# A change to a kernel

A Trainium2 kernel in Tile. Each change is traced through the code before it is run; then its result is given, and at the end why.

## The inputs

From the reference program:

~~~python
D_MODEL = 1024
BATCH = 1
SEQ = 2048
DEPTH = 1
DEC_BATCH = 8
DEC_SEQ = 8
PAST_LEN = 4096
PAGE_SIZE = 128
HEAD_DIM = 64
D_ATTN = D_MODEL // 2
D_RWKV = D_MODEL - D_ATTN
N_HEADS = D_ATTN // HEAD_DIM
N_KV_HEADS = 2
GQA_GROUP = N_HEADS // N_KV_HEADS
D_KV = N_KV_HEADS * HEAD_DIM
WINDOW = 128
BLOCK = 128
ROPE_THETA = 10000.0
RWKV_HEADS = D_RWKV // HEAD_DIM
D_DECAY_LORA = 32
D_A_LORA = 32
D_GATE_LORA = 96
D_SHIFT = 3 * D_RWKV + D_DECAY_LORA + D_A_LORA + D_GATE_LORA
D_IN = D_ATTN + 2 * D_KV + D_SHIFT
D_FF = 2816
CONV_W = 3
RMS_EPS = 1e-6
GN_EPS = 64e-5
NEG_INF = -1e30
kernel_name = "hymba_swa_sink_rwkv7_convffn_step"
_drawn_inputs = setup_inputs
def setup_inputs(seed: int = 0) -> dict:
    key = jax.random.key(seed)
    ks = jax.random.split(key, 32)
    nrm = lambda i, shape, s: jax.random.normal(ks[i], shape, jnp.float32) * s
    unif = lambda i, shape, lo, hi: jax.random.uniform(ks[i], shape, jnp.float32, lo, hi)
    L = DEPTH
    return {
        "x_prompt": nrm(0, (BATCH, SEQ, D_MODEL), 1.0),
        "x_sample": nrm(1, (DEC_BATCH, DEC_SEQ, D_MODEL), 1.0),
        "cache_k_win": nrm(2, (L, DEC_BATCH, WINDOW, N_KV_HEADS, HEAD_DIM), 1.0),
        "cache_v_win": nrm(3, (L, DEC_BATCH, WINDOW, N_KV_HEADS, HEAD_DIM), 1.0),
        "state_shift": nrm(4, (L, DEC_BATCH, D_SHIFT), 1.0),
        "state_wkv": nrm(5, (L, DEC_BATCH, RWKV_HEADS, HEAD_DIM, HEAD_DIM), 0.3),
        "state_conv": nrm(6, (L, DEC_BATCH, CONV_W - 1, D_FF), 1.0),
        "g_pre_mix": 1.0 + nrm(7, (L, D_MODEL), 0.05),
        "w_in": nrm(8, (L, D_MODEL, D_IN), D_MODEL ** -0.5),
        "attn_sinks": nrm(9, (L, N_HEADS), 0.5),
        "mu_shift": unif(10, (L, D_SHIFT), 0.0, 1.0),
        "w0": unif(11, (L, D_RWKV), -1.5, 1.5),
        "w_decay_up": nrm(12, (L, D_DECAY_LORA, D_RWKV), 0.1),
        "a0": nrm(13, (L, D_RWKV), 0.1),
        "w_a_up": nrm(14, (L, D_A_LORA, D_RWKV), 0.1),
        "w_g_up": nrm(15, (L, D_GATE_LORA, D_RWKV), D_GATE_LORA ** -0.5),
        "k_k": 0.85 + nrm(16, (L, D_RWKV), 0.05),
        "k_a": 1.0 + nrm(17, (L, D_RWKV), 0.05),
        "r_k": nrm(18, (L, RWKV_HEADS, HEAD_DIM), 0.1),
        "gn_w": 1.0 + nrm(19, (L, D_RWKV), 0.05),
        "gn_b": nrm(20, (L, D_RWKV), 0.01),
        "w_out": nrm(21, (L, D_MODEL, D_MODEL), D_MODEL ** -0.5),
        "g_post_mix": 1.0 + nrm(22, (L, D_MODEL), 0.05),
        "g_pre_ffn": 1.0 + nrm(23, (L, D_MODEL), 0.05),
        "w_ffn_in": nrm(24, (L, D_MODEL, 2 * D_FF), D_MODEL ** -0.5),
        "conv_w": nrm(25, (L, CONV_W, D_FF), CONV_W ** -0.5),
        "conv_b": nrm(26, (L, D_FF), 0.01),
        "w_ffn_out": nrm(27, (L, D_FF, D_MODEL), D_FF ** -0.5),
        "g_post_ffn": 1.0 + nrm(28, (L, D_MODEL), 0.05),
    }
def setup_inputs(seed=0):
    import zlib
    import numpy as np
    out = dict(_drawn_inputs(seed))
    spreads = {}
    factors = {'attn_sinks': 8.0, 'k_k': 4.585, 'gn_b': 7.68, 'conv_b': 8.0}
    for name, (base, spread) in spreads.items():
        noise = np.random.default_rng([zlib.crc32(name.encode()), seed]).standard_normal(out[name].shape)
        drawn = base * np.exp(spread * noise) if base else spread * noise
        out[name] = __import__('jax').numpy.asarray(drawn.astype(out[name].dtype))
    for name, factor in factors.items():
        out[name] = (out[name] * factor).astype(out[name].dtype)
    return out
~~~

## The kernel

This version passes the check below. Parts that the changes do not touch are left out, as marked.

~~~python
import math
from contextlib import ExitStack
import numpy as np
import concourse.bass as bass
import concourse.tile as tile
from concourse import mybir
F32 = mybir.dt.float32
F32R = mybir.dt.float32r
I32 = mybir.dt.int32
AF = mybir.ActivationFunctionType
ALU = mybir.AluOpType
AX = mybir.AxisListType
PSUM = bass.MemoryType.PSUM
DRAM = bass.MemoryType.DRAM
D = 1024
KT = 8
HD = 64
NH = 8
WIN = 128
DB = 8
DS = 8
NS = DB * DS
FF = 2816
NF = FF // 128
DSH = 1696
RMS_EPS = 1e-6
GN_EPS = 64e-5
T = 256
CH = 64
NC_ = T // CH
TW = T + NS
NB = T // 128
CDEC = math.exp(-0.5)
NEG = -1e30
UW, GW = 288, 512 + NS
XB, WB, XT = 10, 7, 3
V_MU, V_W0, V_A0, V_KK, V_KA, V_RK, V_GW, V_GB, V_GPRE = 0, 14, 18, 22, 26, 30, 34, 38, 42
NV = 50
def newton(v, out, src, scale, eps, tmp):
    x, t = tmp
    v.tensor_scalar(out=x, in0=src, scalar1=scale, scalar2=eps, op0=ALU.mult, op1=ALU.add)
    v.tensor_scalar(out=out.bitcast(I32), in0=x.bitcast(I32), scalar1=1, scalar2=None, op0=ALU.arith_shift_right)
    v.tensor_scalar(out=out.bitcast(I32), in0=out.bitcast(I32), scalar1=-1.0, scalar2=float(0x5F3759DF), op0=ALU.mult, op1=ALU.add)
    for _ in range(3):
        v.tensor_tensor(out=t, in0=out, in1=out, op=ALU.mult)
        v.scalar_tensor_tensor(out=t, in0=t, scalar=-0.5, in1=x, op0=ALU.mult, op1=ALU.mult)
        v.scalar_tensor_tensor(out=out, in0=t, scalar=1.5, in1=out, op0=ALU.add, op1=ALU.mult)
def rsqrt(nc, pool, out, src, scale, eps, n, p, tag="nr"):
    newton(nc.vector, out, src, scale, eps, [pool.tile([128, 8], F32, tag=tag, name=f"nr{i}", bufs=2)[:p, :n] for i in range(2)])
def units(n):
    m = (n + UW - 1) // UW
    return [(i * (n // m), n // m) for i in range(m)]
class Seg:
    BUFS = {"k": 4}
    SHARED = {"v", "bv", "e", "arbk"}
    def __init__(self, c0, n, nb, nl, cl, sfx, scanm, prev, nxt):
        self.c0, self.n, self.nb, self.nl, self.cl, self.sfx = c0, n, nb, nl, cl, sfx
        self.scanm, self.prev, self.next = scanm, prev, nxt
class Mixer:
    def __init__(self, tc, nc, a, seq, oT, pools):
        self.tc, self.nc, self.a, self.seq, self.oT = tc, nc, a, seq, oT
        self.cp, self.sp, self.pp, self.dp = pools
        self.ip = self.sp
        self.gps = ExitStack()
        self.gp = self.gps.enter_context(tc.tile_pool(name="gp", bufs=2))
        self.banks = {}
        self.k_prev = None
        self.v_prev = None
        self.consts()
    def t2(self, name, w=512, p=128, dt=F32, tag="t2", bufs=None):
        t = self.sp.tile([128, w], dt, tag=tag, name=name, **({"bufs": bufs} if bufs else {}))
        return t if p == 128 else t[:p]
    def b4(self, shape, name, tag):
        return self.sp.tile(shape, F32, tag=tag, name=name, bufs={"G": 4, "s": 2, "Gs": 1, "st": 4, "um": 1}[tag])
    def ps(self, name, tag="wk"):
        tag = self.banks.get(tag, tag)
        return self.pp.tile([128, 512], F32, tag=tag, name=name, bufs={"gm": 2, "in": 1, "at": 2, "wk": 2, "py": 1}[tag])
    def rsqrt(self, out, src, scale, eps, n, p=128, tag="nr"):
        rsqrt(self.nc, self.sp, out, src, scale, eps, n, p, tag)
    def consts(self):
        nc, cp, a = self.nc, self.cp, self.a
        for n, shape in (("vec", [128, NV]), ("ident", [128, 128]), ("ones", [128, 128])):
            t = cp.tile(shape, F32, name=n)
# ... lines 84 to 87 left out
        self.omu = cp.tile([128, 14], F32, name="omu")
        v.tensor_scalar(out=self.omu, in0=vec[:, V_MU:V_MU + 14], scalar1=-1.0, scalar2=1.0, op0=ALU.mult, op1=ALU.add)
        self.hw0 = cp.tile([128, 4], F32, name="hw0")
        v.tensor_scalar(out=self.hw0, in0=vec[:, V_W0:V_W0 + 4], scalar1=0.5, scalar2=None, op0=ALU.mult)
        self.ha0 = cp.tile([128, 4], F32, name="ha0")
        v.tensor_scalar(out=self.ha0, in0=vec[:, V_A0:V_A0 + 4], scalar1=0.5, scalar2=None, op0=ALU.mult)
        self.hka = cp.tile([128, 4], F32, name="hka")
        v.tensor_scalar(out=self.hka, in0=vec[:, V_KA:V_KA + 4], scalar1=0.5, scalar2=None, op0=ALU.mult)
        self.oka = cp.tile([128, 4], F32, name="oka")
        v.tensor_scalar(out=self.oka, in0=vec[:, V_KA:V_KA + 4], scalar1=-0.5, scalar2=1.0, op0=ALU.mult, op1=ALU.add)
        self.scanm = cp.tile([128, TW], F32, name="scanm")
# ... lines 99 to 101 left out
        self.carry = cp.tile([128, 14, 1], F32, name="carry")
        nc.gpsimd.memset(self.carry, 0.0)
        self.nshift = cp.tile([128, 14, 8], F32, name="nshift")
        nc.gpsimd.memset(self.nshift, 0.0)
        self.S = []
        for i in range(2):
            s = cp.tile([128, 4, 128], F32, name=f"S{i}")
            nc.vector.memset(s, 0.0)
            self.S.append(s)
        self.si = 0
    def more_consts(self):
        nc, cp, a = self.nc, self.cp, self.a
        for n, shape in (("sel", [128, 32]), ("blockones", [128, 128]),
                         ("wkmask", [128, 128]), ("amask", [128, 256]), ("sink", [128, 8]), ("g_up", [96, 512]),
                         ("smask", [128, 128]), ("samask", [128, 160]), ("ssink", [128, 2]), ("sshift", [128, 14, 8])):
            t = cp.tile(shape, F32, name=n)
            nc.sync.dma_start(out=t, in_=a[n])
            setattr(self, n, t)
    def stacks(self):
# ... lines 121 to 126 left out
        for j in range(2):
            w = cp.tile([96, 512], F32R, name=f"lw{j}")
# ... lines 129 to 131 left out
            nc.vector.tensor_tensor(out=w[64:96], in0=raw[q], in1=w[q].bitcast(F32), op=ALU.subtract)
            self.lw.append(w)
        raw = self.t2("sraw", tag="pT", bufs=2)[0:8]
        nc.sync.dma_start(out=raw, in_=a["sel2"])
        self.sel2 = cp.tile([40, 512], F32R, name="sel2")
        self.d2 = cp.tile([40, TW], F32R, name="d2")
# ... lines 138 to 141 left out
    def stack(self, t, s, j):
        nc = self.nc
        x = self.sp.tile([96, s.n], F32R, tag=f"ls{j}" + s.sfx, name="ls", bufs=1)
        q, o = slice(32 * j, 32 * j + 32), slice(32 - 32 * j, 64 - 32 * j)
        nc.scalar.copy(out=x[q], in_=t[q])
        nc.vector.tensor_copy(out=x[64:96], in_=t[q])
        nc.vector.tensor_tensor(out=x[o], in0=t[q], in1=x[q].bitcast(F32), op=ALU.subtract)
        return x
    def vcol(self, base, i, p=128):
        return self.vec[:p, base + i:base + i + 1]
    def prep_x(self, t0, n, c0):
# ... lines 153 to 155 left out
        ss = sp.tile([128, 4], F32, tag="ss", name="ss", bufs=2)
        w = min(n, 128)
        for i in range(nt):
            for h in range(2):
                xt = self.t2("xt", tag="pT", bufs=2)
                nc.sync.dma_start(out=xt[:w], in_=a["x"][t0 + 128 * i:t0 + 128 * i + w, 512 * h:512 * h + 512])
                nc.scalar.activation(out=xt[:w], in_=xt[:w], func=AF.Square, accum_out=ss[:w, 2 * h + i:2 * h + i + 1])
        nc.vector.tensor_tensor(out=ss[:w, :nt], in0=ss[:w, :nt], in1=ss[:w, 2:2 + nt], op=ALU.add)
        rs = sp.tile([128, 4], F32, tag="rs", name="rs", bufs=2)
        self.rsqrt(rs[:w, :nt], ss[:w, :nt], 1.0 / D, RMS_EPS, nt, w)
        pb = self.ps("rb_ps", "in")
        for i in range(nt):
            dg = sp.tile([128, 128], F32, tag="dg", name="dg", bufs=1)
# ... lines 169 to 172 left out
        for k in range(KT):
            xr = self.t2("xr", w=T, tag="e", bufs=6)
            nc.sync.dma_start(out=xr[:, :n], in_=a["xT"][:, k, t0:t0 + n])
            nc.vector.scalar_tensor_tensor(out=xr[:, :n], in0=xr[:, :n], scalar=self.vcol(V_GPRE, k), in1=rb[:, :n],
                                           op0=ALU.mult, op1=ALU.mult)
            nc.scalar.copy(out=xhi[:, k, c0:c0 + n], in_=xr[:, :n])
            nc.vector.tensor_tensor(out=xlo[:, k, c0:c0 + n], in0=xr[:, :n], in1=xhi[:, k, c0:c0 + n].bitcast(F32), op=ALU.subtract)
    def gemm(self, src, m):
# ... lines 181 to 184 left out
        for k0 in (0, KT // 2):
            w = gp.tile([128, KT // 2, 128], F32, tag="w", name="w", bufs=3)
            nc.sync.dma_start(out=w[:, :, :m], in_=src[:, k0:k0 + KT // 2, :])
            wh = gp.tile([128, KT // 2, 128], F32R, tag="wh", name="wh", bufs=3)
            nc.scalar.copy(out=wh[:, :, :m], in_=w[:, :, :m])
            wl = gp.tile([128, KT // 2, 128], F32R, tag="wl", name="wl", bufs=3)
            nc.gpsimd.tensor_tensor(out=wl[:, :, :m], in0=w[:, :, :m], in1=wh[:, :, :m].bitcast(F32), op=ALU.subtract)
            halves.append((k0, wh, wl))
        ps = self.ps("gm", "gm")
        for k0, wh, wl in halves:
# ... lines 195 to 197 left out
        for k0, wh, wl in halves:
# ... lines 199 to 201 left out
    def f(self, s, tag, name, bufs):
        own = s.sfx and tag not in Seg.SHARED
        return self.sp.tile([128, s.n], F32, tag=tag + s.sfx if own else tag, name=name + s.sfx, bufs=Seg.BUFS.get(tag, 1) if own else bufs)
    def shift(self, i, pss, tag, bufs):
# ... lines 206 to 208 left out
        for s, ps in zip(self.segs, pss):
            r3 = lambda t: t.rearrange("p (b l) -> p b l", l=s.nl)
            out = self.f(s, tag, tag, bufs)
            h = sp.tile([128, s.nb, s.nl + 1], F32, tag="h" + s.sfx, name="h", bufs=2)[:m]
# ... lines 213 to 217 left out
            nc.vector.scalar_tensor_tensor(out=r3(out[:m]), in0=h[:, :, 0:s.nl], scalar=self.vcol(V_MU, i, m), in1=r3(hm),
                                           op0=ALU.mult, op1=ALU.add)
            outs.append(out)
        return outs
    def rwkv_inputs(self):
# ... lines 223 to 229 left out
        for s, t in zip(segs, sg):
# ... lines 231 to 233 left out
            s.EC = self.sp.tile([128, s.n // s.cl, 4], F32, tag="ec" + s.sfx, name="ec", bufs=2)
        ks = []
        pss = [self.ps("ss_ps", "in") for _ in segs]
        for p in range(4):
            kk = self.shift(p, self.gemm(a["w_all"][p], 128), "k", 4)
            for s, k, ps in zip(segs, kk, pss):
                k2 = self.f(s, "e", "k2", 6)
                nc.scalar.activation(out=k2, in_=k, func=AF.Square, scale=self.vcol(V_KK, p))
                nc.tensor.matmul(ps[0:8, :s.n], self.sel[:, 8 * p:8 * p + 8], k2, start=p == 0, stop=p == 3)
            ks.append(kk)
        for s, ps in zip(segs, pss):
            d2 = self.f(s, "e", "d2", 6)[0:8]
# ... lines 246 to 255 left out
    def pair_inputs(self, s, p, k, r, vt):
# ... lines 257 to 267 left out
        v.tensor_tensor_scan(out=L, data0=s.scanm, data1=L, initial=0.0, op0=ALU.mult, op1=ALU.add)
        r3 = lambda t: t.rearrange("p (c t) -> p c t", t=s.cl)
        e1 = sp.tile([128, n // s.cl, s.cl + 1], F32, tag="e1" + s.sfx, name="e1", bufs=2)
        nc.gpsimd.memset(e1[:, :, 0:1], 1.0)
# ... lines 272 to 274 left out
        ar = sp.tile([128, n // 64, 128], F32, tag="arbk", name="ar", bufs=16)
        bk = sp.tile([128, n // 64, 128], F32, tag="arbk", name="bk", bufs=16)
        half = lambda t, i: t[:, :, 64 * i:64 * i + 64].rearrange("p m (c t) -> p (m c) t", t=s.cl) if n > 64 and s.cl == 64 \
            else t[:, 0, 64 * i:64 * i + 64].rearrange("p (c t) -> p c t", t=s.cl)
        v.tensor_scalar(out=b1, in0=tha, scalar1=0.5, scalar2=0.5, op0=ALU.mult, op1=ALU.add)
        v.tensor_tensor(out=b1, in0=b1, in1=e2, op=ALU.mult)
# ... lines 281 to 294 left out
        v.tensor_tensor(out=bv, in0=vt, in1=pb, op=ALU.mult)
        s.AR.append(ar), s.BK.append(bk), s.V.append(vt), s.BV.append(bv)
    def scores(self, G, ars, bks, mask):
        nc = self.nc
        pe, po = self.ps("sc_e"), self.ps("sc_o")
        for p in range(4):
            nc.tensor.matmul(pe[:, 128 * p:128 * p + 128], bks[p][0:64], ars[p][0:64], start=True, stop=True)
            nc.tensor.matmul(po[:, 128 * p:128 * p + 128], bks[p][64:128], ars[p][64:128], start=True, stop=True)
        m = mask.unsqueeze(1).to_broadcast([128, 4, 128])
        Gv = G.rearrange("p (q e) t -> p e q t", e=2)
        for i, ps in enumerate((pe, po)):
            nc.vector.tensor_tensor(out=Gv[:, i], in0=ps.rearrange("p (q t) -> p q t", t=128), in1=m, op=ALU.mult)
        return G
    def invert(self, Gs, steps):
        nc, sp, v = self.nc, self.sp, self.nc.vector
        n = len(Gs)
        nb = n * 16
        full = steps > 32
        dg = self.dp.tile([128, 1024], F32, tag="dg", name="dgr")
        for c, G in enumerate(Gs):
            for b in range(2):
                q = slice(32 * b, 32 * b + 32)
# ... lines 317 to 319 left out
        gb = self.ip.tile([128, 32, 32], F32, tag="iv", name="gb", bufs=3)
        nc.sync.dma_start(out=gb[:nb], in_=dg[:nb, :].rearrange("q (s t) -> q s t", t=32))
        tt = self.ip.tile([128, 32, 32], F32, tag="iv", name="tt", bufs=3)
        tmp = self.ip.tile([128, 32, 32], F32, tag="iv", name="tmp", bufs=3)
        nc.gpsimd.memset(tt[:nb], 0.0)
        nc.gpsimd.memset(tt[:nb].rearrange("q s t -> q (s t)")[:, 0:1024:33], 1.0)
        for j in range(31):
            c0 = j // steps * steps
            i1 = min(32, c0 + steps)
            m, w = i1 - j - 1, j + 1 - c0
            if m == 0:
# ... lines 331 to 337 left out
        dx = self.dp.tile([128, 1024], F32, tag="dx", name="dxr")
        nc.sync.dma_start(out=dx[:nb, :], in_=xx[:nb].rearrange("q s t -> q (s t)"))
        if full:
            dt = self.dp.tile([128, 1024], F32, tag="dt", name="dtr")
            nc.scalar.dma_start(out=dt[:nb, :], in_=tt[:nb].rearrange("q s t -> q (s t)"))
        for c, G in enumerate(Gs):
# ... lines 344 to 347 left out
            if full:
                zt = sp.tile([64, 256], F32, tag="zt", name="zt", bufs=2)
# ... lines 350 to 360 left out
    def bk_tok(self, bks, name):
        nc = self.nc
        ps = self.ps("bkt")
        for p in range(4):
            nc.tensor.transpose(ps[:, 128 * p:128 * p + 128], bks[p], self.ident)
        t = self.t2(name, tag="bkt", bufs=2)
        nc.scalar.copy(out=t, in_=ps)
        return t
    def solve(self, G, uv, state):
# ... lines 370 to 374 left out
        for p in range(4):
            ls = state(p)
            for i, (l, r) in enumerate(ls):
                nc.tensor.matmul(pr[0:64, 128 * p:128 * p + 128], l, r, start=False, stop=p == 3 and i == len(ls) - 1)
        rhs = self.t2("rhs", tag="rhs", bufs=2)[0:64]
# ... lines 380 to 384 left out
    def outputs(self, py, G, uv, state):
        nc = self.nc
        hq = [slice(64 * h, 64 * h + 64) for h in range(NH)]
        for p in range(4):
            for i, (l, r) in enumerate(state(p)):
                nc.tensor.matmul(py[:, 128 * p:128 * p + 128], l, r, start=p == 0 and i == 0, stop=False)
        for h in range(NH):
            nc.tensor.matmul(py[:, hq[h]], G[:, h, 64:128], uv[:, hq[h]], start=False, stop=h == NH - 1)
    def chain(self, s, Gs):
        nc, sp, v = self.nc, self.sp, self.nc.vector
        AR, BK, V, EC = s.AR, s.BK, s.V, s.EC
# ... lines 396 to 400 left out
        for c in range(NC_):
            if c % 2 == 0:
# ... lines 403 to 409 left out
                y = self.t2("y", tag="y", bufs=2)
                ys.append(y)
            uv, G = uvs[c], Gs[c]
            bkt = self.bk_tok([b[:, c, :] for b in BK], "bkt")
            S, Sn = self.S[self.si], self.S[1 - self.si]
            self.si = 1 - self.si
            se = sp.tile([128, 4, 64], F32, tag="se", name="se", bufs=1)
            ec = EC[:, c, :].unsqueeze(2).to_broadcast([128, 4, 64])
            for q in hh:
                nc.gpsimd.tensor_tensor(out=se[q], in0=S[q, :, q], in1=ec[q], op=ALU.mult)
            self.solve(G, uv, lambda p: [(AR[p][:, c, 0:64], S[:, p, :])])
            pS = self.ps("pS")
            for p in range(4):
# ... lines 423 to 426 left out
            if c % 2 == 0:
                py = self.ps("py", "py")
            self.outputs(y_rows(py, c), G, uv, lambda p: [(AR[p][:, c, 64:128], S[:, p, :])])
            if c % 2 == 1:
                nc.scalar.copy(out=y, in_=py)
        return ys
    def groupnorm(self, y, w=128):
        nc, sp, v = self.nc, self.sp, self.nc.vector
        y3 = y[:w].rearrange("q (h d) -> q h d", d=HD)
        st = sp.tile([128, 8], F32, tag="st", name="st", bufs=4)[:w]
# ... lines 437 to 441 left out
        var = sp.tile([128, 8], F32, tag="st", name="var", bufs=4)[:w]
        v.tensor_reduce(out=var, in_=sq.rearrange("q (h d) -> q h d", d=HD), op=ALU.add, axis=AX.X)
        rs = sp.tile([128, 8], F32, tag="st", name="rsg", bufs=4)[:w]
        self.rsqrt(rs, var, 1.0 / HD, GN_EPS, 8, w, "nrg")
        v.tensor_tensor(out=y3, in0=y3, in1=rs.unsqueeze(2).to_broadcast([w, 8, HD]), op=ALU.mult)
    def finish(self, ys, s, t0):
        nc, v = self.nc, self.nc.vector
        n, BV, sg = s.n, s.BV, s.sg
        for p in range(0, 4, 2):
# ... lines 451 to 455 left out
            for j in range(2):
                for i, y in enumerate(ys):
                    w = min(128, n - 128 * i)
                    nc.tensor.transpose(pt3[:, j, 128 * i:128 * i + w], y[:w, 128 * (p + j):128 * (p + j) + 128], self.ident[:w, :w])
# ... lines 460 to 462 left out
            v.tensor_tensor(out=o3, in0=o3, in1=pg3, op=ALU.mult)
            nc.sync.dma_start(out=self.oT[4 + p:6 + p, :, t0:t0 + n].rearrange("j q t -> q j t"), in_=o3)
    def qkv(self, g):
        nc, sp, a, v = self.nc, self.sp, self.a, self.nc.vector
        segs = self.segs
        for s in segs:
            c = self.seq if s.sfx else T * g
            s.tabs = [self.f(s, x, x, 1) for x in ("cosT", "sinT")]
            for t, x in zip(s.tabs, ("cosT", "sinT")):
                nc.scalar.dma_start(out=t, in_=a[x][:, c:c + s.n])
            s.q = sp.tile([128, 4, s.n], F32, tag="q" + s.sfx, name="q", bufs=1)
            s.kx = self.f(s, "kx", "kx", 2)
        for i in range(5):
            for s, ps in zip(segs, self.gemm(a["w_all"][12 + i], 128)):
                dst = s.q[:, i] if i < 4 else s.kx
                raw, sw = self.f(s, "e", "qraw", 6), self.f(s, "e", "qsw", 6)
                nc.scalar.copy(out=raw, in_=ps)
# ... lines 480 to 485 left out
        for s, ps in zip(segs, self.gemm(a["w_all"][17], 128)):
# ... lines 487 to 489 left out
            s.vts = sp.tile([w, s.n // w, 128], F32, tag="vt" + s.sfx, name="vts", bufs=1 if s.sfx else 2)
# ... lines 491 to 494 left out
    def softmax(self, s, w, sink, nh, kw):
        nc, sp, v = self.nc, self.sp, self.nc.vector
        small = lambda n: sp.tile([128, 8], F32, tag="sm", name=n, bufs=10)[:w, :nh]
# ... lines 498 to 509 left out
    def attend(self, g, s):
# ... lines 511 to 513 left out
        for i in range(NB):
            if i > 0:
                blocks.append(([(kx[:, 128 * i - 128:128 * i + 128], 256)], [vts[:, i - 1, :], vts[:, i, :]]))
            elif self.k_prev is not None:
                blocks.append(([(self.k_prev[:, T - 128:T], 128), (kx[:, 0:128], 128)], [self.v_prev[:, NB - 1, :], vts[:, 0, :]]))
            else:
                blocks.append(([(kx[:, 0:128], 128)], [vts[:, 0, :]]))
        self.k_prev, self.v_prev = kx, vts
        def scores(i, kv):
# ... lines 523 to 564 left out
    def sample_attend(self, sg):
# ... lines 566 to 570 left out
        qs = sp.tile([128, DB, 4, DS], F32, tag="bkt", name="qs", bufs=2)
# ... lines 572 to 574 left out
        for hb in range(2):
            s = sp.tile([128, 2, 192], F32, tag="rhs", name="ssc", bufs=2)
# ... lines 577 to 606 left out
    def sample_rwkv(self, s):
        nc, sp, a, v = self.nc, self.sp, self.a, self.nc.vector
        hh = [slice(0, 64), slice(64, 128)]
        SAR, SBK, V, SEC = [t[:, 0, :] for t in s.AR], [t[:, 0, :] for t in s.BK], s.V, s.EC
        G = s.G
# ... lines 612 to 620 left out
        for p in range(4):
            st = self.b4([128, DB, 128], "st0", "st")
            nc.gpsimd.memset(st, 0.0)
            for q in hh:
                nc.sync.dma_start(out=st[q, :, q], in_=a["s0T"][p, q])
            sts.append(st)
        def masked(x):
            def state(p):
                am = sp.tile([128, DB, 64], F32, tag="rhs", name="am", bufs=2)
                nc.gpsimd.tensor_tensor(out=am, in0=SAR[p][:, x:x + 64].unsqueeze(1).to_broadcast([128, DB, 64]), in1=bm, op=ALU.mult)
                return [(am[:, b, :], sts[p][:, b, :]) for b in range(DB)]
            return state
        self.solve(G, uv, masked(0))
        py = self.ps("spy", "py")
        self.outputs(py[0:64], G, uv, masked(64))
        y = self.t2("ysm", tag="y", bufs=1)
        nc.scalar.copy(out=y[0:64], in_=py[0:64])
        rm = sp.tile([128, DB], F32, tag="rm", name="rm", bufs=1)
        nc.scalar.dma_start(out=rm, in_=a["rowm2"])
        for p in range(4):
            um = self.b4([128, DB, 128], "um", "um")
            nc.gpsimd.tensor_tensor(out=um, in0=uv[:, 128 * p:128 * p + 128].unsqueeze(1).to_broadcast([128, DB, 128]),
                            in1=rm.unsqueeze(2).to_broadcast([128, DB, 128]), op=ALU.mult)
            st = sts[p]
            sn = sp.tile([128, DB, 64], F32, tag="rhs", name="sn", bufs=2)
            for hb in range(2):
                pS = self.ps("spS")
                nc.tensor.matmul(pS, bkt[:, 128 * p:128 * p + 128], um[:, 4 * hb:4 * hb + 4].rearrange("q b d -> q (b d)"),
                                 start=True, stop=True)
                p4 = pS.rearrange("q (b d) -> q b d", d=128)
                for q in hh:
                    v.tensor_tensor(out=sn[q, 4 * hb:4 * hb + 4], in0=p4[q, :, q], in1=st[q, 4 * hb:4 * hb + 4, q], op=ALU.add)
            nc.gpsimd.tensor_tensor(out=sn, in0=sn, in1=SEC[:, :, p].unsqueeze(2).to_broadcast([128, DB, 64]), op=ALU.mult)
            nc.sync.dma_start(out=a["o_wkv_s"][p], in_=sn)
        self.groupnorm(y, NS)
        self.finish([y], s, self.seq)
    def sample_place(self, on):
        self.sp, self.banks = (self.tp, {"wk": "gm", "py": "in", "at": "gm"}) if on else (self.ip, {})
    def sample_scores(self, sm):
        self.tp = self.gps.enter_context(self.tc.tile_pool(name="tp", bufs=1, reuse_waits="tile"))
        self.sample_place(True)
        sm.G = self.b4([128, NH, 128], "Gs", "Gs")
        self.scores(sm.G, [t[:, 0, :] for t in sm.AR], [t[:, 0, :] for t in sm.BK], self.smask)
        self.invert([sm.G], DS)
        self.sample_place(False)
    def sample(self, sm):
        nc, a = self.nc, self.a
        self.sample_place(True)
        self.sample_rwkv(sm)
        self.sample_attend(sm)
        pk = self.ps("pks", "at")
        nc.tensor.transpose(pk[:NS, 0:128], sm.kx, self.ident)
        ks = self.sp.tile([NS, 128], F32, tag="bm", name="ks", bufs=1)
        nc.scalar.copy(out=ks, in_=pk[:NS, 0:128])
        for new, old, t in (("o_k_s", "ck", ks), ("o_v_s", "cv", sm.vts[:, 0, :])):
            nc.sync.dma_start(out=a[new][:, 0:WIN - DS, :], in_=a[old][:, DS:, :])
            for b in range(DB):
                nc.scalar.dma_start(out=a[new][b, WIN - DS:, :], in_=t[DS * b:DS * b + DS])
        nc.scalar.dma_start(out=a["o_shift_s"], in_=self.nshift)
        self.sample_place(False)
    def start(self, g, sample):
        gp = self.gp
        pr = Seg(0, T, 1, T, CH, "", self.scanm[:, 0:T], self.carry, self.carry)
        sm = Seg(T, NS, DB, DS, DS, "_s", self.scanm[:, T:TW], self.sshift if sample else None, self.nshift)
        self.segs = [pr, sm] if sample else [pr]
        self.xhi = gp.tile([128, KT, TW], F32R, tag="xhi", name="xhi", bufs=1)
        self.xlo = gp.tile([128, KT, TW], F32R, tag="xlo", name="xlo", bufs=1)
        self.prep_x(T * g, T, 0)
        if sample:
            self.prep_x(self.seq, NS, T)
    def group(self, g, sample, last, nxt):
        nc, a = self.nc, self.a
        pr, sm = self.segs[0], self.segs[-1]
        self.rwkv_inputs()
        self.qkv(g)
        if nxt:
            self.start(*nxt)
        else:
            self.gps.close()
        if sample:
            self.sample_scores(sm)
        Gs = [self.scores(self.b4([128, NH, 128], "G", "G"), [t[:, c, :] for t in pr.AR], [t[:, c, :] for t in pr.BK], self.wkmask)
              for c in range(NC_)]
        self.invert(Gs, CH)
        self.attend(g, pr)
        if sample:
            self.sample(sm)
        ys = self.chain(pr, Gs)
        for y in ys:
            self.groupnorm(y)
        self.finish(ys, pr, T * g)
        if last:
            nc.scalar.dma_start(out=a["o_k"], in_=pr.kx[:, T - 128:T])
            nc.scalar.dma_start(out=a["o_v"], in_=pr.vts[:, NB - 1, :])
            nc.scalar.dma_start(out=a["o_shift"], in_=self.carry[:, :, 0])
            for q in (slice(0, 64), slice(64, 128)):
                nc.scalar.dma_start(out=a["o_wkv"][q], in_=self.S[self.si][q, :, q])
def y_rows(y, c):
    return y[64 * (c % 2):64 * (c % 2) + 64]
def mix_phase(tc, nc, a, seq, oT):
    with tc.tile_pool(name="cp", bufs=1) as cp, tc.tile_pool(name="sp", bufs=2) as sp, \
            tc.tile_pool(name="pp", bufs=2, space=PSUM) as pp, tc.tile_pool(name="dp", bufs=2, space=DRAM) as dp:
        m = Mixer(tc, nc, a, seq, oT, (cp, sp, pp, dp))
        ng = seq // T
        smp = [g == ng - 1 for g in range(ng)]
        m.start(0, smp[0])
        m.more_consts()
        m.stacks()
        for g in range(ng):
            m.group(g, smp[g], g == ng - 1, (g + 1, smp[g + 1]) if g + 1 < ng else None)
        m.gps.close()
def split_weights(nc, pool, src, bufs, parts=None):
    w = pool.tile([128, D], F32, tag="w", name="w", bufs=3)
    nc.sync.dma_start(out=w, in_=src)
    wh = pool.tile([128, D], F32R, tag="wh", name="wh", bufs=bufs)
    wl = pool.tile([128, D], F32R, tag="wl", name="wl", bufs=bufs)
    nc.scalar.copy(out=wh, in_=w)
    nc.gpsimd.tensor_tensor(out=wl, in0=w, in1=wh.bitcast(F32), op=ALU.subtract)
    return wh, wl
class FFN:
    def __init__(self, tc, nc, a, seq, oT, x2, xn, pools):
        self.tc, self.nc, self.a, self.seq, self.oT, self.x2, self.xn = tc, nc, a, seq, oT, x2, xn
        self.cp, self.sp, self.pp = pools
        cp = self.cp
        self.ones = cp.tile([128, 128], F32, name="fones")
        nc.scalar.dma_start(out=self.ones, in_=a["ones"])
        self.gT = cp.tile([128, 3 * KT], F32, name="gT")
        nc.scalar.dma_start(out=self.gT, in_=a["gT"])
        self.cw = cp.tile([128, NF, 4], F32, name="cw")
        nc.scalar.dma_start(out=self.cw, in_=a["cw"])
        self.sconv = cp.tile([128, NF, DB, 2], F32, name="sconv")
        nc.scalar.dma_start(out=self.sconv, in_=a["sconv"])
        self.nconv = cp.tile([128, NF, DB, 2], F32, name="nconv")
        self.zcar = cp.tile([128, NF, 2], F32, name="zcar")
        nc.gpsimd.memset(self.zcar, 0.0)
    def ps(self, name, tag, bufs):
        return self.pp.tile([128, 512], F32, tag=tag, name=name, bufs=bufs)
    def t(self, tag, bufs, w, dt=F32, width=UW):
        return self.sp.tile([128, width], dt, tag=tag, name=tag, bufs=bufs)[:, :w]
    def weights(self, src):
        return split_weights(self.nc, self.sp, src, WB)
    def parts(self, hi, lo, src, eng):
        self.nc.scalar.copy(out=hi, in_=src)
        eng.tensor_tensor(out=lo, in0=src, in1=hi.bitcast(F32), op=ALU.subtract)
    def square(self, acc, x, first):
        nc = self.nc
        if first:
            nc.scalar.activation(out=acc, in_=x, func=AF.Square)
        else:
            sq = self.t("sq", 2, x.shape[1])
            nc.scalar.activation(out=sq, in_=x, func=AF.Square)
            nc.gpsimd.tensor_tensor(out=acc, in0=acc, in1=sq, op=ALU.add)
    def rms(self, acc, w):
        v = self.nc.vector
        ps = self.ps("ms", "o", 4)[:, :w]
        self.nc.tensor.matmul(ps, self.ones, acc, start=True, stop=True)
        r = self.t("rb", 2, w)
        newton(v, r, ps, 1.0 / D, RMS_EPS, [self.t("nr", 2, w) for _ in range(2)])
        return r
    def mixed(self, t0, w):
        nc, a, v = self.nc, self.a, self.nc.vector
        hi, lo, m, st = [], [], [], {}
        def load():
            for k in range(KT):
                r = self.t("r", 3, w)
                nc.sync.dma_start(out=r, in_=self.oT[k, :, t0:t0 + w])
                hi.append(self.t("oh", KT, w, F32R)), lo.append(self.t("ol", KT, w, F32R))
                self.parts(hi[k], lo[k], r, v)
        def product(c):
            wh, wl = self.weights(a["w_out"][c])
            ps = self.ps("mx", "o", 4)[:, :w]
            for i, (u, x) in enumerate(((wh, hi), (wh, lo), (wl, hi))):
                for k in range(KT):
                    nc.tensor.matmul(ps, u[:, 128 * k:128 * k + 128], x[k], start=i == 0 and k == 0, stop=i == 2 and k == KT - 1)
            m.append(self.t("mx", KT, w))
            nc.scalar.copy(out=m[c], in_=ps)
            if c == 0:
                st["s"] = self.t("sa", 2, w)
            self.square(st["s"], m[c], c == 0)
        def norm():
            st["r"] = self.rms(st["s"], w)
        def residual():
            st["s"] = self.t("sa", 2, w)
            for c in range(KT):
                x = self.t("xt", XT, w)
                nc.sync.dma_start(out=x, in_=a["xT"][:, c, t0:t0 + w])
                v.scalar_tensor_tensor(out=m[c], in0=m[c], scalar=self.gT[:, c:c + 1], in1=st["r"], op0=ALU.mult, op1=ALU.mult)
                v.tensor_tensor(out=m[c], in0=m[c], in1=x, op=ALU.add)
                nc.scalar.dma_start(out=self.x2[c, :, t0:t0 + w], in_=m[c])
                self.square(st["s"], m[c], c == 0)
        def store():
            for c in range(KT):
                x = self.t("xt", XT, w)
                v.scalar_tensor_tensor(out=x, in0=m[c], scalar=self.gT[:, KT + c:KT + c + 1], in1=st["r"], op0=ALU.mult, op1=ALU.mult)
                nc.scalar.dma_start(out=self.xn[c, :, t0:t0 + w], in_=x)
        two = lambda c: lambda: [product(c + i) for i in range(2)]
        return [load, two(0), two(2), two(4), two(6), norm, residual, norm, store]
    def load(self, t0, n, sample):
        nc, v = self.nc, self.nc.vector
        np_ = n - (NS if sample else 0)
        nblk = (n + 511) // 512
        blks = [(i * (n // nblk), n // nblk) for i in range(nblk)]
        xhi, xlo = [], []
        for k in range(KT):
            hi, lo = [self.t(x, XB, n, F32R, GW) for x in ("xhi", "xlo")]
            for o, w in units(n):
                r = self.t("r", 3, w)
                nc.sync.dma_start(out=r, in_=self.xn[k, :, t0 + o:t0 + o + w])
                self.parts(hi[:, o:o + w], lo[:, o:o + w], r, v)
            xhi.append(hi), xlo.append(lo)
        return t0, n, np_, blks, xhi, xlo, sample
    def project(self, grp, accs, fc, hid, w2):
        nc, v = self.nc, self.nc.vector
        for o, w in grp[3]:
            for c in range(KT):
                q = slice(128 * c, 128 * c + 128)
                ps = self.ps("pf", "o", 4)[:, :w]
                for j in range(2):
                    (hh, hl), (wh, wl) = hid[j], w2[j]
                    nc.tensor.matmul(ps, wh[:, q], hh[:, o:o + w], start=j == 0, stop=False)
                    nc.tensor.matmul(ps, wh[:, q], hl[:, o:o + w], start=False, stop=False)
                    nc.tensor.matmul(ps, wl[:, q], hh[:, o:o + w], start=False, stop=j == 1)
                acc = accs[c][:, o:o + w]
                if fc == 0:
                    v.tensor_copy(out=acc, in_=ps)
                else:
                    v.tensor_tensor(out=acc, in0=acc, in1=ps, op=ALU.add)
            if fc == NF - 2:
                for o2, w2_ in units(w):
                    self.close([x[:, o + o2:o + o2 + w2_] for x in accs], grp[0] + o + o2, w2_, grp[-1])
    def close(self, acc, t0, w, last):
        nc, a, v = self.nc, self.a, self.nc.vector
        xs = []
        def load():
            xs.append(self.t(*(("ol", KT) if last else ("xt", XT)), w))
            nc.sync.dma_start(out=xs[-1], in_=self.x2[len(xs) - 1, :, t0:t0 + w])
        for _ in range(KT if last else XT):
            load()
        s = self.t("sa", 2, w)
        for c in range(KT):
            self.square(s, acc[c], c == 0)
        r = self.rms(s, w)
        for c in range(KT):
            x = xs[c]
            v.scalar_tensor_tensor(out=acc[c], in0=acc[c], scalar=self.gT[:, 2 * KT + c:2 * KT + c + 1], in1=r, op0=ALU.mult, op1=ALU.mult)
            v.tensor_tensor(out=x, in0=x, in1=acc[c], op=ALU.add)
            nc.scalar.dma_start(out=a["y"][c, :, t0:t0 + w], in_=x)
            if len(xs) < KT:
                load()
    def run(self, groups):
        a = self.a
        todo = None
        steps = lambda t0, n, _: [s for o, w in units(n) for s in self.mixed(t0 + o, w)]
        first = steps(*groups[0])
        m = len(first) // 2
        for i in range(m + 5):
            for j in (i, m + i - 5):
                if i < m if j == i else j >= m:
                    first[j]()
        nxt = self.load(*groups[0])
        for gi in range(len(groups)):
            grp = nxt
            t0, n, np_, blks, xhi, xlo, sample = grp
            rest = steps(*groups[gi + 1]) if gi + 1 < len(groups) else []
            accs = None
            for fc in range(0, NF, 2):
                hid = []
                for f in range(fc, fc + 2):
                    hid.append(self.hidden(f, xhi, xlo, n, np_, blks, sample))
                    if rest:
                        rest.pop(0)()
                w2 = [self.weights(a["w2"][f]) for f in range(fc, fc + 2)]
                if todo:
                    self.project(*todo)
                if accs is None:
                    accs = [self.t("acc", KT, n, F32, GW) for _ in range(KT)]
                todo = (grp, accs, fc, hid, w2)
            if gi + 1 < len(groups):
                nxt = self.load(*groups[gi + 1])
        self.project(*todo)
    def hidden(self, f, xhi, xlo, n, np_, blks, sample):
        nc, sp, a, v = self.nc, self.sp, self.a, self.nc.vector
        pss = []
        for g in range(2):
            wh, wl = self.weights(a["w1"][f, g])
            out = []
            for o, w in blks:
                ps = self.ps("pz", "z", 4)
                for k in range(KT):
                    c = slice(128 * k, 128 * k + 128)
                    nc.tensor.matmul(ps[:, :w], wh[:, c], xhi[k][:, o:o + w], start=k == 0, stop=False)
                    nc.tensor.matmul(ps[:, :w], wh[:, c], xlo[k][:, o:o + w], start=False, stop=False)
                    nc.tensor.matmul(ps[:, :w], wl[:, c], xhi[k][:, o:o + w], start=False, stop=k == KT - 1)
                out.append(ps)
            pss.append(out)
        cw = lambda j: self.cw[:, f, j:j + 1]
        z = sp.tile([128, 580], F32, tag="zz", name="zz", bufs=2)
        c = sp.tile([128, GW], F32, tag="c", name="c", bufs=2)
        nc.gpsimd.tensor_copy(out=z[:, 0:2], in_=self.zcar[:, f, :])
        zs = None
        if sample:
            zs = sp.tile([128, DB, DS + 2], F32, tag="zs", name="zs", bufs=2)
            nc.gpsimd.tensor_copy(out=zs[:, :, 0:2], in_=self.sconv[:, f])
        for ps, (o, w) in zip(pss[0], blks):
            m = min(w, np_ - o)
            nc.scalar.copy(out=z[:, 2 + o:2 + o + m], in_=ps[:, :m])
            if m < w:
                nc.scalar.copy(out=zs[:, :, 2:], in_=ps[:, m:w].rearrange("p (b l) -> p b l", l=DS))
            nc.scalar.activation(out=c[:, o:o + w], in_=ps[:, :w], func=AF.Identity, scale=cw(2), bias=cw(3))
        for j in range(2):
            v.scalar_tensor_tensor(out=c[:, :np_], in0=z[:, j:j + np_], scalar=cw(j), in1=c[:, :np_], op0=ALU.mult, op1=ALU.add)
            if sample:
                cs = c[:, np_:n].rearrange("p (b l) -> p b l", l=DS)
                v.scalar_tensor_tensor(out=cs, in0=zs[:, :, j:j + DS], scalar=cw(j), in1=cs, op0=ALU.mult, op1=ALU.add)
        nc.gpsimd.tensor_copy(out=self.zcar[:, f, :], in_=z[:, np_:np_ + 2])
        if sample:
            nc.gpsimd.tensor_copy(out=self.nconv[:, f], in_=zs[:, :, DS:DS + 2])
        nc.scalar.activation(out=c[:, :n], in_=c[:, :n], func=AF.Silu)
        for ps, (o, w) in zip(pss[1], blks):
            v.tensor_tensor(out=c[:, o:o + w], in0=c[:, o:o + w], in1=ps[:, :w], op=ALU.mult)
        hh = sp.tile([128, GW], F32R, tag="hh", name="hh", bufs=4)
        hl = sp.tile([128, GW], F32R, tag="hl", name="hl", bufs=4)
        nc.scalar.copy(out=hh[:, :n], in_=c[:, :n])
        nc.gpsimd.tensor_tensor(out=hl[:, :n], in0=c[:, :n], in1=hh[:, :n].bitcast(F32), op=ALU.subtract)
        return hh, hl
    def finish(self):
        self.nc.scalar.dma_start(out=self.a["o_conv"], in_=self.zcar)
        self.nc.scalar.dma_start(out=self.a["o_conv_s"], in_=self.nconv)
def ffn_phase(tc, nc, a, seq, oT, x2, xn):
    with tc.tile_pool(name="cp2", bufs=1, reuse_waits="tile") as cp, tc.tile_pool(name="sp2", bufs=2, reuse_waits="tile") as sp, \
            tc.tile_pool(name="pp2", bufs=2, space=PSUM, reuse_waits="tile") as pp:
        m = FFN(tc, nc, a, seq, oT, x2, xn, (cp, sp, pp))
        starts = list(range(0, seq, 512))
        m.run([(t0, min(512, seq - t0) + (NS if t0 == starts[-1] else 0), t0 == starts[-1]) for t0 in starts])
        m.finish()
def layout(inp):
    f = lambda x: np.ascontiguousarray(x, dtype=np.float32)
    o = {}
    xp, xs = np.asarray(inp["x_prompt"])[0], np.asarray(inp["x_sample"]).reshape(NS, D)
    seq = xp.shape[0]
    x = np.concatenate([xp, xs], 0)
    n = x.shape[0]
    o["x"] = f(x)
    o["xT"] = f(x.T.reshape(KT, 128, n).transpose(1, 0, 2))
    w = np.asarray(inp["w_in"])[0]
    kt = lambda c: c.reshape(KT, 128, -1).transpose(1, 0, 2)
    rw = w[:, 768:]
    tiles = [rw[:, 512 + 128 * p:640 + 128 * p] for p in range(4)]
    tiles += [rw[:, 128 * p:128 * p + 128] for p in range(4)]
    tiles += [rw[:, 1024 + 128 * p:1152 + 128 * p] for p in range(4)]
    hq = lambda h: w[:, 64 * h:64 * h + 64]
    tiles += [np.concatenate([hq(g), hq(g + 4)], 1) for g in range(4)]
    tiles += [w[:, 512:640], w[:, 640:768]]
    o["w_all"] = f(np.stack([kt(t) for t in tiles]))
    o["w_l"] = f(kt(rw[:, 1536:]))
    def shift_tiles(v):
        v = np.asarray(v, np.float32).reshape(-1, DSH)
        out = np.zeros((14, 128, v.shape[0]), np.float32)
        for p in range(4):
            out[p] = v[:, 512 + 128 * p:640 + 128 * p].T
            out[4 + p] = v[:, 128 * p:128 * p + 128].T
            out[8 + p] = v[:, 1024 + 128 * p:1152 + 128 * p].T
        out[12, :64] = v[:, 1536:1600].T
        out[13, :96] = v[:, 1600:].T
        return out
    vec = np.zeros((128, NV), np.float32)
    vec[:, V_MU:V_MU + 14] = shift_tiles(inp["mu_shift"])[:, :, 0].T
    for b, k in ((V_W0, "w0"), (V_A0, "a0"), (V_KK, "k_k"), (V_KA, "k_a"), (V_RK, "r_k"), (V_GW, "gn_w"), (V_GB, "gn_b")):
        vec[:, b:b + 4] = np.asarray(inp[k]).reshape(4, 128).T
    vec[:, V_GPRE:V_GPRE + 8] = np.asarray(inp["g_pre_mix"]).reshape(8, 128).T
    o["vec"] = vec
    o["sshift"] = f(shift_tiles(inp["state_shift"]).transpose(1, 0, 2))
    sink = np.asarray(inp["attn_sinks"]).reshape(NH)
    o["sink"] = f(np.broadcast_to(sink, (128, NH)))
    o["ssink"] = f(np.tile(np.repeat(sink.reshape(2, 4).T, DS, axis=0), (4, 1)))
    o["lora_up"] = f(np.concatenate([np.asarray(inp["w_decay_up"])[0], np.asarray(inp["w_a_up"])[0]], 0))
    o["g_up"] = f(np.asarray(inp["w_g_up"])[0])
    o["ckT"] = f(np.asarray(inp["cache_k_win"])[0].transpose(2, 3, 0, 1).reshape(128, DB, WIN))
    o["ck"] = f(np.asarray(inp["cache_k_win"])[0].reshape(DB, WIN, 128))
    o["cv"] = f(np.asarray(inp["cache_v_win"])[0].reshape(DB, WIN, 128))
    s0 = np.asarray(inp["state_wkv"])[0].reshape(DB, 4, 2, HD, HD)
    o["s0T"] = f(s0.transpose(1, 2, 4, 0, 3).reshape(4, 128, DB, HD))
    wo = np.asarray(inp["w_out"])[0]
    heads = [wo[64 * h:64 * h + 64] for h in range(NH)]
    rows = np.concatenate([np.concatenate([heads[g], heads[g + 4]], 0) for g in range(4)] + [wo[512:]], 0)
    o["w_out"] = f(rows.reshape(KT, 128, KT, 128).transpose(2, 1, 0, 3).reshape(KT, 128, D))
    w1 = np.asarray(inp["w_ffn_in"])[0]
    o["w1"] = f(w1.reshape(KT, 128, 2, NF, 128).transpose(3, 2, 1, 0, 4).reshape(NF, 2, 128, D))
    o["w2"] = f(np.asarray(inp["w_ffn_out"])[0].reshape(NF, 128, D))
    cw = np.concatenate([np.asarray(inp["conv_w"])[0], np.asarray(inp["conv_b"])], 0)
    o["cw"] = f(cw.reshape(4, NF, 128).transpose(2, 1, 0))
    o["sconv"] = f(np.asarray(inp["state_conv"])[0].reshape(DB, 2, NF, 128).transpose(3, 2, 0, 1))
    o["gT"] = f(np.stack([np.asarray(inp[k])[0] for k in ("g_post_mix", "g_pre_ffn", "g_post_ffn")]).reshape(3 * KT, 128).T)
    o.update(constants(seq))
    return o, seq
def constants(seq):
    o = {}
    i = np.arange(128)
    o["ident"] = np.eye(128, dtype=np.float32)
    o["ones"] = np.ones((128, 128), np.float32)
    o["blockones"] = ((i[:, None] // 64) == (i[None] // 64)).astype(np.float32)
    sel = np.zeros((128, 4, 8), np.float32)
    for p in range(4):
        sel[:64, p, 2 * p] = 1
# ... lines 1025 to 1046 left out
    pos = np.concatenate([np.arange(seq), np.tile(4096 + np.arange(DS), DB)]).astype(np.float32)
    ang = inv[:, None] * pos[None]
    cos, sin = np.cos(ang), np.sin(ang)
    o["cosT"] = np.ascontiguousarray(np.tile(cos, (4, 1)), dtype=np.float32)
    o["sinT"] = np.ascontiguousarray(np.concatenate([-sin, sin, -sin, sin], 0), dtype=np.float32)
    return o
def out_shapes(seq):
    return {"y": (KT, 128, seq + NS), "o_k": (128, 128), "o_v": (128, 128), "o_shift": (128, 14), "o_wkv": (128, 4, 64),
            "o_conv": (128, NF, 2), "o_k_s": (DB, WIN, 128), "o_v_s": (DB, WIN, 128), "o_shift_s": (128, 14, DB),
            "o_wkv_s": (4, 128, DB, HD), "o_conv_s": (128, NF, DB, 2)}
# ... lines 1057 to 1059 left out
    def unshift(t):
        t = t.transpose(1, 0, 2)
        rows = [t[4 + p] for p in range(4)] + [t[p] for p in range(4)] + [t[8 + p] for p in range(4)] + [t[12, :64], t[13, :96]]
        return np.concatenate(rows, 0).T
# ... lines 1064 to 1077 left out
def program(tc, nc, a, seq):
    with tc.tile_pool(name="xd", bufs=1, space=DRAM) as xd:
        oT = xd.tile([KT, 128, seq + NS], F32, name="oT")
        x2 = xd.tile([KT, 128, seq + NS], F32, name="x2d")
        xn = xd.tile([KT, 128, seq + NS], F32, name="xnd")
        mix_phase(tc, nc, a, seq, oT)
        ffn_phase(tc, nc, a, seq, oT, x2, xn)
def kernel(**inputs):
    import concourse.bacc as bacc
    from concourse.bass_utils import run_bass_kernel_spmd
    arrays, seq = layout(inputs)
    nc = bacc.Bacc("TRN2", target_bir_lowering=False, num_devices=1)
    a = {n: nc.dram_tensor("in_" + n, x.shape, mybir.dt.from_np(x.dtype), kind="ExternalInput").ap() for n, x in arrays.items()}
    for n, shape in out_shapes(seq).items():
        a[n] = nc.dram_tensor("out_" + n, shape, F32, kind="ExternalOutput").ap()
    with tile.TileContext(nc) as tc:
        program(tc, nc, a, seq)
    r = run_bass_kernel_spmd(nc, [{"in_" + n: x for n, x in arrays.items()}], core_ids=[0]).results[0]
    return assemble({n: r["out_" + n] for n in out_shapes(seq)}, inputs, seq)
~~~

## The check

Each version is built for the chip and then run in the instruction-level simulator with its race detector on. The run must end, and the outputs must be finite and agree with the reference within bounds. A version can fail by a data race, a semaphore race, a deadlock, NaN or inf, wrong values, a read of memory that it has not written, or a refusal by the build. The simulator fills memory that was never written with NaN and refuses most reads of bytes that still belong to an earlier tile. Tile gives a tile its slot at its first write; tiles of one tag take their slots in the order in which the code first writes them, while other ready work may be reordered; a deadlock over slots is found when the kernel is built.

## Change 1, to the kernel above

~~~diff
--- before.py
+++ after.py
@@ -777,7 +777,7 @@
         r = self.t("rb", 2, w)
         newton(v, r, ps, 1.0 / D, RMS_EPS, [self.t("nr", 2, w) for _ in range(2)])
         return r
-    def mixed(self, t0, w):
+    def mixed(self, t0, w, tag=("mx", KT, UW)):
         nc, a, v = self.nc, self.a, self.nc.vector
         hi, lo, m, st = [], [], [], {}
         def load():
@@ -792,7 +792,7 @@
             for i, (u, x) in enumerate(((wh, hi), (wh, lo), (wl, hi))):
                 for k in range(KT):
                     nc.tensor.matmul(ps, u[:, 128 * k:128 * k + 128], x[k], start=i == 0 and k == 0, stop=i == 2 and k == KT - 1)
-            m.append(self.t("mx", KT, w))
+            m.append(self.t(tag[0], tag[1], w, F32, tag[2]))
             nc.scalar.copy(out=m[c], in_=ps)
             if c == 0:
                 st["s"] = self.t("sa", 2, w)
@@ -814,7 +814,8 @@
                 v.scalar_tensor_tensor(out=x, in0=m[c], scalar=self.gT[:, KT + c:KT + c + 1], in1=st["r"], op0=ALU.mult, op1=ALU.mult)
                 nc.scalar.dma_start(out=self.xn[c, :, t0:t0 + w], in_=x)
         two = lambda c: lambda: [product(c + i) for i in range(2)]
-        return [load, two(0), two(2), two(4), two(6), norm, residual, norm, store]
+        rest = lambda: None
+        return [load, two(0), two(2), two(4), two(6), rest, norm, residual, rest, norm, store]
     def load(self, t0, n, sample):
         nc, v = self.nc, self.nc.vector
         np_ = n - (NS if sample else 0)
@@ -871,7 +872,8 @@
         a = self.a
         todo = None
         steps = lambda t0, n, _: [s for o, w in units(n) for s in self.mixed(t0 + o, w)]
-        first = steps(*groups[0])
+        t0, n, _ = groups[0]
+        first = [s for i, (o, w) in enumerate(units(n)) for s in self.mixed(t0 + o, w, ("acc", KT, GW) if i else ("mx", KT, UW))]
         m = len(first) // 2
         for i in range(m + 5):
             for j in (i, m + i - 5):
~~~

### Trace

1. The diff, hunk by hunk:
   - `mixed` gains `tag=("mx", KT, UW)`.
   - The product's tile becomes `self.t(tag[0], tag[1], w, F32, tag[2])`, in SBUF pool `sp2`.
   - The step list gains two no-op `rest` entries, going from 9 to 11 steps.
   - `run` unpacks `groups[0]` and builds `first` with the second unit's products in tag `acc` (8 slots, width GW = 576).
   - `m = len(first) // 2` changes value, so the interleave shifts.

2. Argument order. `def t(self, tag, bufs, w, dt=F32, width=UW)` receives ("acc", 8, 256, F32, 576). The other user is `self.t("acc", KT, n, F32, GW)`, with the same shape and the same bufs. No tag grows, so there is no new space. `mx` keeps 8 tiles of UW.

3. Does the interleave still run every step once? SEQ = 2048 gives groups[0] = (0, 512, False). units(512) has m = 2, giving (0,256) and (256,256). So `first` has 22 entries, m = 11, and i runs 0..15 with second index i + 6. First branch: i < 11. Second branch: j >= 11, meaning i >= 5, up to j = 21. All 22 run once, each unit in order.

4. Emission order, with A and B the two units:
   - i = 0..4: A load and its four product pairs.
   - i = 5: A rest, B load.
   - i = 6: A norm, B two(0).
   - i = 7: A residual, B two(2).
   - i = 8: A rest, B two(4).
   - i = 9: A norm, B two(6).
   - i = 10: A store, B rest.
   - i = 11..15: B norm, residual, rest, norm, store.

5. Can `sa` (2 slots) now deadlock, since B's first sum is allocated before A's second? First-write order is A1 (i = 1), B1 (i = 6), A2 (i = 7), B2 (i = 12).
   - A1's last reader is the `rms` matmul of A norm at i = 6, emitted before B two(0), so A2 finds that slot.
   - B1 lives until B norm at i = 11.
   - A2 is last read at i = 9, so B2 has room.
   - At most two are live at any point in this order.

6. PSUM tag `o`, 4 banks. At i = 6 it is one `ms` bank for A, read by `newton`, then two `mx` banks for B. B's drain `nc.scalar.copy(out=m[c], in_=ps)` now targets `acc`, which has no earlier user in this phase, so these banks do not depend on A's `mx` slots being released at A store. The first products fill 8 of 8 `acc` slots and never ask for a ninth.

7. Other tags:
   - `oh`/`ol` (8 each): B load at i = 5 follows A two(6) at i = 4, the last reader of A's halves.
   - `rb` (2): A's first is read by residual at i = 7, A's second (i = 9) by store at i = 10, B's at i = 11 and 14. Each is consumed before its slot returns.
   - `xt` (3): A residual, A store, B residual and B store use it in that order, each tile ending in a vector op or a store DMA.

8. Do the real `accs` overlap B's products? They are first written in `project` at `if fc == 0: v.tensor_copy(out=acc, in_=ps)`. B's last reader is its `store` (i = 15), emitted before `nxt = self.load(*groups[0])`. Tile waits on those releases, and they need nothing from a later `project`. Every accumulator column 0..511 is overwritten at fc = 0, so no product value leaks into a sum.

9. Later groups: does `rest.pop(0)()` drain the longer list? One pop per f, f = 0..21, is 22 pops. Groups 1 and 2 have n = 512, two units. Group 3 has 576: (576 + 287)//288 = 2 units of 288. Each list has 22 entries, so the final `store` is popped at f = 21, just before `nxt = self.load(*groups[gi + 1])` reads `xn`. It fits with zero spare, so no column of `xn` goes unwritten.

10. Does the later timetable disturb `close`? For groups 0 and 1, `close` runs inside the first `project` of the next group, after pops 0 and 1 (load, two(0)). The first five steps are unchanged, so that meeting of `sa`, `xt` and `o` is unchanged. The second unit there runs at f = 11..21, when no `close` is emitted. Its `mx` tiles follow the first unit's store at f = 10.

11. Names: `rest` in `mixed` is a separate local from `rest` in `run`; the `i` in the comprehension is scoped to it; the `steps` lambda has its own t0 and n, and the loop rebinds both at `t0, n, np_, ... = grp`. DRAM `x2` and `xn` are Tile tiles with the same columns as before, so their order stays tracked. `values` and `mix_phase`'s hidden lines are not involved.

12. Weighing: the riskiest new access is B's product in an `acc` slot later taken by an accumulator, closed by B's store being emitted before the first `project`. The tightest count is 22 steps against 22 pops, which matches. No fault was found; the forecast is a pass.

Verdict before the run: it passes the check (chance of passing: 93 in 100).

### Result

The version passed the check.

## Why change 1 passed

A near version deadlocked:

~~~text
DeadlockException: Deadlock detected!
Tile zz_17599 (needed by I-17601, InstTensorCopy from kernel.py::920) is waiting for a slot of tag 'zz' (without tag= or offset=, a tile's tag is its name) of pool 'sp2' (bufs=2); all of that tag's slots are held by zz_17308, zz_17432.
Tile zs_28655 (needed by I-28656, InstTensorCopy from kernel.py::924) is waiting for a slot of tag 'zs' (without tag= or offset=, a tile's tag is its name) of pool 'sp2' (bufs=2); all of that tag's slots are held by zs_28141, zs_28276.
[cut]
~~~

From that version to this one:

~~~diff
--- before.py
+++ after.py
@@ -778,5 +778,5 @@
         newton(v, r, ps, 1.0 / D, RMS_EPS, [self.t("nr", 2, w) for _ in range(2)])
         return r
-    def mixed(self, t0, w):
+    def mixed(self, t0, w, tag=("mx", KT, UW)):
         nc, a, v = self.nc, self.a, self.nc.vector
         hi, lo, m, st = [], [], [], {}
@@ -793,5 +793,5 @@
                 for k in range(KT):
                     nc.tensor.matmul(ps, u[:, 128 * k:128 * k + 128], x[k], start=i == 0 and k == 0, stop=i == 2 and k == KT - 1)
-            m.append(self.t("mx", KT, w))
+            m.append(self.t(tag[0], tag[1], w, F32, tag[2]))
             nc.scalar.copy(out=m[c], in_=ps)
             if c == 0:
@@ -873,5 +873,6 @@
         todo = None
         steps = lambda t0, n, _: [s for o, w in units(n) for s in self.mixed(t0 + o, w)]
-        first = steps(*groups[0])
+        t0, n, _ = groups[0]
+        first = [s for i, (o, w) in enumerate(units(n)) for s in self.mixed(t0 + o, w, ("acc", KT, GW) if i else ("mx", KT, UW))]
         m = len(first) // 2
         for i in range(m + 5):
~~~

The fragile place is the overlap of the first group's two 256-column units, A and B. With 11 steps a unit, trip 6 emits A norm then B two(0), trip 7 A residual, and A store comes only at trip 10.

In the near version B's `m.append(self.t("mx", KT, w))` asks for a ninth `mx` tile while A holds all 8 until its store. B's first `sa` tile is written by `self.square(st["s"], m[c], c == 0)`, so it waits for that slot. A residual's `sa` tile stands later in the code, and tiles of one tag are first written in code order, so it waits for B's. A store needs the second norm, which reads that tile: a cycle. The ms bank of A's second norm (trip 9, emitted before B two(6)) stands likewise behind B's first six product banks in tag `o`, 4 slots.

`("acc", KT, GW) if i else ("mx", KT, UW)` breaks it: B's products take 8 `acc` slots, free until the first `project`.

The message names only `zz` and `zs` in its printed part. Their first writes need only `zcar` and `sconv`, so two of each take slots and the third waits; likely a consequence of the stalled start. The deciding rule is the order of first writes in a tag, stated with the check. In the 9-step kernel A residual preceded B two(0).

On a chip. No chip run of this version is shown, and a pass in the simulator leaves that open.

The trace in hindsight. The forecast was right. Steps 4 to 6 decided it: the emission order, the `sa` order A1, B1, A2, B2, and the finding that B's drains "do not depend on A's `mx` slots being released at A store". Step 5 did not spell out that B1's write needs `m[0]`, but step 6 supplies the missing half. Recounted: 22 steps in `first`, m = 11, second index i + 6, trips 0 to 15; 22 pops for each later list of 22, the last group 576 columns in two units of 288. The pass settles the doubts over `sa` order, reuse of `acc` and the exact drain of the list. No step rested on left-out lines.

To carry over. When two interleaved units of work are shifted against each other, check each shared tag for a later unit's tile whose first write waits on a slot the earlier unit frees only after taking its own next tile of another shared tag.
